# A change to a kernel

A Trainium2 kernel in Tile. Each change is traced through the code before it is run; then its result is given, and at the end why.

## The reference

~~~python
import numpy as np
def setup_inputs():
    B, H, S = (2, 8, 2112)
    max_rel = 16
    return {'logits': np.random.randn(B, H, S, S).astype(np.float32), 'rel_bias': np.random.randn(H, 2 * max_rel + 1).astype(np.float32)}
def reference(logits, rel_bias):
    B, H, S, _ = logits.shape
    max_rel = 16
    pos = np.arange(S)
    rel = pos[:, None] - pos[None, :]
    rel_clipped = np.clip(rel, -max_rel, max_rel) + max_rel
    bias = rel_bias[:, rel_clipped].copy()
    logits = logits + bias[None, :, :, :]
    logits = logits - logits.max(axis=-1, keepdims=True)
    exp = np.exp(logits)
    return (exp / exp.sum(axis=-1, keepdims=True)).astype(np.float32)
import numpy as _np_drawn
_drawn = setup_inputs
def setup_inputs():
    _np_drawn.random.seed(92544728)
    return _drawn()
~~~

## The kernel

This version passes the check below.

~~~python
from contextlib import ExitStack
import concourse.bass as bass
import concourse.tile as tile
from concourse import bass_utils, mybir
from concourse._compat import with_exitstack
FP32 = mybir.dt.float32
I32 = mybir.dt.int32
ACTF = mybir.ActivationFunctionType
ALU = mybir.AluOpType
ENG = mybir.EngineType
@with_exitstack
def kernel_body(
    ctx: ExitStack,
    tc: tile.TileContext,
    logits: bass.AP,
    rel_bias: bass.AP,
    out: bass.AP,
):
    nc = tc.nc
    P = 128
    B, H, S, S2 = logits.shape
    assert S == S2
    MR = 16
    W = 2 * MR + 1
    NB = S // W
    K = H // 2
    assert NB * W == S and 2 * NB == P and H % 2 == 0
    FW = S + W - 1
    BIG = 3.0e38
    NBUF = 4
    SIZES = [6, 5, 6, 5, 6, 5]
    R = max(SIZES)
    assert sum(SIZES) == W
    CH = [(b, sum(SIZES[:i]), r) for b in range(B) for i, r in enumerate(SIZES)]
    NT = len(CH)
    assert NT % NBUF == 0
    io = ctx.enter_context(tc.tile_pool(name="io", bufs=1))
    X = [io.tile([P, R * S], FP32, tag=f"X{b}", name=f"X{b}") for b in range(NBUF)]
    F = io.tile([P, FW], FP32, tag="F", name="F")
    rbP = io.tile([P, H // 2, W], FP32, tag="rbP", name="rbP")
    rbK = io.tile([P, W], FP32, tag="rbK", name="rbK")
    rest = io.tile([P, NB], FP32, tag="rest", name="rest")
    nmax = io.tile([P, NBUF * R], FP32, tag="nmax", name="nmax")
    tot = io.tile([P, NBUF * R], FP32, tag="tot", name="tot")
    rec = io.tile([P, NBUF * R], FP32, tag="rec", name="rec")
    ps = ctx.enter_context(tc.tile_pool(name="ps", bufs=1, space=bass.MemoryType.PSUM))
    Z = ps.tile([P, 512], FP32, tag="Z", name="Z")
    eq, lt, gt = (Z[:, i * NB : (i + 1) * NB] for i in range(3))
    def view(t, offset, dims):
        return bass.AP(tensor=t.tensor, offset=t.offset + offset, ap=[[list(t.ap[0])[0], P]] + dims)
    def rows(t, k, m, s0, n):
        b, j, r = CH[m]
        return bass.AP(
            tensor=t.tensor,
            offset=t.offset + (b * H * S + j + s0) * S + k * (2 * S * S),
            ap=[[W * S, P], [1, n * S]],
        )
    with tc.tile_critical(no_gpsimd_drain=True):
        ld = [nc.alloc_semaphore(f"ld{b}") for b in range(NBUF)]
        st = [nc.alloc_semaphore(f"st{b}") for b in range(NBUF)]
        added = nc.alloc_semaphore("added")
        expd = nc.alloc_semaphore("expd")
        scaled = nc.alloc_semaphore("scaled")
        scaledA = nc.alloc_semaphore("scaledA")
        inv = nc.alloc_semaphore("inv")
        invA = nc.alloc_semaphore("invA")
        rb = nc.alloc_semaphore("rb")
        idx = nc.alloc_semaphore("idx")
        dve = nc.alloc_semaphore("dve")
        def take(eng, sem, n):
            eng.wait_ge(sem, n).then_inc(sem, -n)
        def load(k, m):
            b, r = m % NBUF, CH[m][2]
            nc.sync.dma_start(out=X[b][:, 0 : r * S], in_=rows(logits, k, m, 0, r)).then_inc(ld[b], 16)
        def store(k, m, s0=0, n=None):
            b, n = m % NBUF, n or CH[m][2]
            if s0 < DV:
                take(nc.sync, scaled, DV)
            if s0 + n > DV:
                take(nc.sync, scaledA, s0 + n - DV)
            nc.sync.dma_start(
                out=rows(out, k, m, s0, n), in_=X[b][:, s0 * S : (s0 + n) * S]
            ).then_inc(st[b], 16)
        for m in range(NBUF):
            load(0, m)
        rbB = view(F, 0, [[1, H * W]])
        nc.scalar.dma_start(
            out=rbB,
            in_=bass.AP(tensor=rel_bias.tensor, offset=rel_bias.offset, ap=[[0, P], [1, H * W]]),
        ).then_inc(rb, 16)
        for p0 in (0, NB):
            nc.gpsimd.iota(
                F[p0 : p0 + NB, H * W : H * W + NB], pattern=[[-1, NB]], base=0,
                channel_multiplier=1, allow_small_or_imprecise_dtypes=True,
            ).then_inc(idx, 1)
        v = nc.vector
        done = [0]
        def then(ins):
            done[0] += 1
            ins.then_inc(dve, 1)
        def settle():
            take(v, dve, done[0])
            done[0] = 0
        v.wait_ge(idx, 2)
        iq = F[:, H * W : H * W + NB]
        for m, op in ((eq, ALU.is_equal), (lt, ALU.is_gt), (gt, ALU.is_lt)):
            then(v.tensor_scalar(out=m, in0=iq, scalar1=0.0, scalar2=None, op0=op))
        v.wait_ge(rb, 16)
        for h in range(2):
            p = slice(h * NB, (h + 1) * NB)
            src = bass.AP(tensor=F.tensor, offset=F[p].offset + h * W,
                          ap=[[list(F.ap[0])[0], NB], [2 * W, K], [1, W]])
            then(v.tensor_copy(out=rbP[p], in_=src))
        settle()
        def strip(k):
            then(v.tensor_copy(out=rbK[:, :], in_=rbP[:, bass.ds(k, 1), :]))
            settle()
            low, high = rbK[:, W - 1 : W], rbK[:, 0:1]
            blocks = view(F, MR, [[W, NB], [1, W]])
            then(v.tensor_tensor(out=blocks, in0=view(eq, 0, [[1, NB], [0, W]]),
                                 in1=view(rbK, W - 1, [[0, NB], [-1, W]]), op=ALU.mult))
            then(v.tensor_scalar(out=rest, in0=lt, scalar1=low, scalar2=None, op0=ALU.mult))
            then(v.tensor_copy(out=F[:, 0:MR], in_=low.to_broadcast([P, MR])))
            then(v.tensor_copy(out=F[:, FW - MR : FW], in_=high.to_broadcast([P, MR])))
            settle()
            then(v.scalar_tensor_tensor(out=rest, in0=gt, scalar=high, in1=rest, op0=ALU.mult, op1=ALU.add))
            settle()
            then(v.tensor_tensor(out=blocks, in0=blocks, in1=view(rest, 0, [[1, NB], [0, W]]), op=ALU.add))
            settle()
        def row(m, i):
            return X[m % NBUF][:, i * S : (i + 1) * S]
        def col(t, m, i, n=1):
            c = m % NBUF * R + i
            return t[:, c : c + n]
        DV = 3
        def add(m):
            take(v, ld[m % NBUF], 16)
            j, r = CH[m][1:]
            for i in range(r):
                v.tensor_tensor_reduce(
                    out=row(m, i), in0=row(m, i), in1=F[:, W - 1 - j - i : W - 1 - j - i + S],
                    scale=-1.0, scalar=BIG, op0=ALU.add, op1=ALU.min, accum_out=col(nmax, m, i),
                ).then_inc(added, 1)
        def exps(m):
            for i in range(CH[m][2]):
                take(nc.scalar, added, 1)
                nc.scalar.activation(
                    out=row(m, i), in_=row(m, i), func=ACTF.Exp, scale=-1.0, bias=col(nmax, m, i),
                    accum_out=col(tot, m, i),
                ).then_inc(expd, 1)
        def scale(m):
            r = CH[m][2]
            take(v, expd, r)
            v.reciprocal(out=col(rec, m, 0, r), in_=col(tot, m, 0, r)).then_inc(inv, 1)
            v.wait_ge(inv, 1).then_inc(inv, -1)
            v.sem_inc(invA, 1)
            for i in range(DV):
                v.tensor_scalar_mul(out=row(m, i), in0=row(m, i), scalar1=col(rec, m, i)).then_inc(scaled, 1)
        def scale_rest(m):
            take(nc.scalar, invA, 1)
            for i in range(DV, CH[m][2]):
                nc.scalar.activation(
                    out=row(m, i), in_=row(m, i), func=ACTF.Copy, scale=col(rec, m, i),
                ).then_inc(scaledA, 1)
        with nc.Fori(0, K, 1, engines=[ENG.DVE]) as k:
            strip(k)
            for m in range(NT):
                add(m)
                scale(m)
        with nc.Fori(0, K, 1, engines=[ENG.Activation]):
            for m in range(NT):
                exps(m)
                scale_rest(m)
        def turn(k, first, stop):
            for n in range(first, stop):
                store(k + n // NT, n % NT)
                take(nc.sync, st[(n - 1) % NBUF], 16)
                load(k + (n + 3) // NT, (n + 3) % NT)
        store(0, 0)
        with nc.Fori(0, K - 1, 1, engines=[ENG.SP]) as k:
            turn(k, 1, NT + 1)
        turn(K - 1, 1, NT - 3)
        for m in range(NT - 3, NT - 1):
            store(K - 1, m)
        r = CH[NT - 1][2]
        store(K - 1, NT - 1, 0, DV)
        store(K - 1, NT - 1, DV, r - DV)
        for b in range(NBUF):
            take(nc.sync, st[b], 32 if b == (NT - 1) % NBUF else 16)
_INS = ['logits', 'rel_bias']
_OUTS = [((2, 8, 2112, 2112), 'float32')]
def kernel(**inputs):
    import numpy as _np
    import concourse.bacc as _bacc
    import concourse.tile as _tile
    from concourse import mybir as _mybir
    from concourse.bass_utils import run_bass_kernel_spmd as _run
    nc = _bacc.Bacc("TRN2", target_bir_lowering=False, num_devices=1)
    arrays, args = {}, []
    for name in _INS:
        a = _np.ascontiguousarray(inputs[name])
        if a.dtype.kind in "iu":
            a = a.astype(_np.int64)
        arrays[f"in_{name}_dram"] = a
        args.append(nc.dram_tensor(f"in_{name}_dram", a.shape, _mybir.dt.from_np(a.dtype), kind="ExternalInput").ap())
    for i, (shape, dtype) in enumerate(_OUTS):
        dt = _mybir.dt.from_np(_np.dtype(dtype))
        args.append(nc.dram_tensor(f"out_{i}_dram", shape, dt, kind="ExternalOutput").ap())
    with _tile.TileContext(nc) as tc:
        kernel_body(tc, *args)
    r = _run(nc, [arrays], core_ids=[0])
    got = tuple(r.results[0][f"out_{i}_dram"] for i in range(len(_OUTS)))
    return got[0]
~~~

## The check

Each version is built for the chip and then run in the instruction-level simulator with its race detector on. The run must end, and the outputs must be finite and agree with the reference within bounds. A version can fail by a data race, a semaphore race, a deadlock, NaN or inf, wrong values, a read of memory that it has not written, or a refusal by the build. The simulator fills memory that was never written with NaN and refuses most reads of bytes that still belong to an earlier tile. Tile gives a tile its slot at its first write; tiles of one tag take their slots in the order in which the code first writes them, while other ready work may be reordered; a deadlock over slots is found when the kernel is built. The race detector takes semaphore waits and drains, with what follows from them, as order. Queue order serves between TensorE's matmuls and transposes, except in the row-tile case below; on another engine it does not order a compute instruction's write after an earlier compute instruction's read, whatever the distance. It also counts as data races, when nothing orders them, two engines on one PSUM bank and 32-partition quadrant, reads included; two matmuls from different row tiles of one tiling mode into one bank and quadrant; and two Pool instructions in which different Q7 cores both read or both write the same 16 partitions, the cores being counted from each operand's start partition. A wait on an engine's compute instruction covers its earlier compute instructions. Most reads of SBUF or PSUM bytes last written under another tensor's name are refused, padding included.

## Change 1, to the kernel above

~~~diff
--- before.py
+++ after.py
@@ -65,6 +65,7 @@
         inv = nc.alloc_semaphore("inv")
         invA = nc.alloc_semaphore("invA")
         rb = nc.alloc_semaphore("rb")
+        zero = nc.alloc_semaphore("zero")
         idx = nc.alloc_semaphore("idx")
         dve = nc.alloc_semaphore("dve")
         def take(eng, sem, n):
@@ -83,10 +84,13 @@
             ).then_inc(st[b], 16)
         for m in range(NBUF):
             load(0, m)
-        rbB = view(F, 0, [[1, H * W]])
+        Q = 32
+        step = list(F.ap[0])[0]
+        nc.vector.memset(F[:, 0 : H * W], 0.0).then_inc(zero, 1)
+        nc.scalar.wait_ge(zero, 1)
         nc.scalar.dma_start(
-            out=rbB,
-            in_=bass.AP(tensor=rel_bias.tensor, offset=rel_bias.offset, ap=[[0, P], [1, H * W]]),
+            out=bass.AP(tensor=F.tensor, offset=F.offset, ap=[[Q * step, P // Q], [1, H * W]]),
+            in_=bass.AP(tensor=rel_bias.tensor, offset=rel_bias.offset, ap=[[0, P // Q], [1, H * W]]),
         ).then_inc(rb, 16)
         for p0 in (0, NB):
             nc.gpsimd.iota(
@@ -106,6 +110,8 @@
         for m, op in ((eq, ALU.is_equal), (lt, ALU.is_gt), (gt, ALU.is_lt)):
             then(v.tensor_scalar(out=m, in0=iq, scalar1=0.0, scalar2=None, op0=op))
         v.wait_ge(rb, 16)
+        then(v.stream_shuffle(out=F[:, 0 : H * W], in_=F[:, 0 : H * W], mask=[0] * Q))
+        settle()
         for h in range(2):
             p = slice(h * NB, (h + 1) * NB)
             src = bass.AP(tensor=F.tensor, offset=F[p].offset + h * W,
~~~

### Trace

1. The diff, hunk by hunk.
- Hunk 1: new semaphore `zero`.
- Hunk 2: `rbB` goes; `Q = 32`, `step`; a VectorE memset of `F[:, 0:264]` (H*W = 8*33 = 264) increments `zero`; ScalarE waits on it; the `rel_bias` DMA writes 4 partitions of `F` in place of 128 and still increments `rb` by 16.
- Hunk 3: an in-place `stream_shuffle` on `F[:, 0:264]` with `mask=[0]*32`, counted on `dve`, then a new `settle()`.

2. Is the memset ordered before the DMA that overwrites part of it? The increment sits on the memset itself: `nc.vector.memset(...).then_inc(zero, 1)`. `nc.scalar.wait_ge(zero, 1)` stands before `dma_start` on the issuing queue. `zero` goes 0 to 1 once, outside every loop, with one waiter, so the wait has one way of being met. The memset is fp32 into SBUF, legal for VectorE.

3. Does the memset meet the iotas? They write `F[p0:p0+64, 264:328]`; the memset ends at column 263. The columns are disjoint. The next VectorE instructions, the three `tensor_scalar`, read `iq` (264..327) after `v.wait_ge(idx, 2)` and write `Z` columns 0..191. None touches the memset's bytes.

4. Can the new wait close a cycle? The memset is VectorE's first instruction in the section and waits on no semaphore. Chain: memset, `zero`, DMA issue on ScalarE, `rb`, `v.wait_ge(rb, 16)`. ScalarE reaches `take(nc.scalar, added, 1)` only after issuing the DMA, so nothing points backwards.

5. Where does the DMA land? `step` is one row of `F` in elements, as `view` uses it. The pattern `[[32*step, 4], [1, 264]]` names partitions 0, 32, 64, 96, columns 0..263; the last start is 96 < 128. The source `[[0, 4], [1, 264]]` repeats the 264 values of `rel_bias` four times. Is a step of 32 rows in dim 0 legal? The Trainium skill, "SBUF — State Buffer", states the one-row step for compute-engine operands. The Trainium skill, "DMA: Bandwidth & Descriptors", says a DMA takes its partition from dim 0, warns of partition steps in later dims, and allows a repeating source. Here the partition step is in dim 0 and the later dim is unit-step within the row. Whether the builder accepts a 32-row stride there, the Trainium skill does not say. That stays an open risk, not a shown fault.

6. Does `rb` still mean completion? The same DMA page gives k as the largest value up to 16 dividing both slowest dims: k = 4. The sequencer posts 12 at once and four engines post 1 each after their data. The wait is for the full 16, and only this DMA uses `rb`.

7. What does the shuffle read, and is it ordered? It covers 128 partitions by 264 columns. Partitions 0, 32, 64, 96 hold DMA data, the others the memset's zeros, all written under `F`. Both writers precede it by semaphores: memset to `zero` to DMA to `rb` to `v.wait_ge(rb, 16)`. This chain also orders the shuffle's write after the memset's write on the same engine without leaning on queue order.

8. Are the values right? A mask of 32 zeros is a 32-way permutation taking lane 0 for each lane of a group, so partition p receives partition 32*(p//32): 5 from 0, 40 from 32, 70 from 64, 127 from 96. Each source holds the whole table, so every partition ends as the old broadcast left it. Does working in place spoil the source? Lane 0 maps to itself, so the source rows keep their values. The single input and the output both start at partition 0 in SBUF.

9. The `dve` count. `done` is 3 after the masks, 4 after the shuffle; the new `settle()` waits for 4 and subtracts 4, giving 0. All four increments are needed to reach 4. The two `rbP` copies raise it to 2 and the old `settle()` now takes 2 instead of 5. `done` is 0 entering `strip`. The copies read columns h*33 + 66k + 0..32, highest 33+198+32 = 263, after the new `settle()`, which closes the read after the shuffle's write.

10. Later overwrites. `strip(0)` writes `F` columns 0..2143 after the second `settle()`, which covers the `rbP` copies and the earlier mask reads of `iq`. Trips k = 1..3 take the table from `rbP`. No tile is added.

11. Weighing. No race, cycle, unwritten read or changed value was found. The riskiest new access is the shuffle on bytes written by the memset and the DMA, closed by `v.wait_ge(rb, 16)` behind `nc.scalar.wait_ge(zero, 1)`, with the new `settle()` after it. The remaining doubt is a build refusal of the strided destination or of the in-place shuffle, which the printed lines do not show. The forecast is a pass.

Verdict before the run: it passes the check (chance of passing: 77 in 100).

### Result

The version passed the check. It also gave the right result on a Trainium2 chip.

## Why change 1 passed

A near version read memory that it had not written, or went out of bounds:

~~~text
RuntimeError: Attempt to read data for sbuf tensor F_62 (id: 10) accessed memory that's partially uninitialized
~~~

From that version to this one:

~~~diff
--- before.py
+++ after.py
@@ -66,4 +66,5 @@
         invA = nc.alloc_semaphore("invA")
         rb = nc.alloc_semaphore("rb")
+        zero = nc.alloc_semaphore("zero")
         idx = nc.alloc_semaphore("idx")
         dve = nc.alloc_semaphore("dve")
@@ -86,4 +87,6 @@
         Q = 32
         step = list(F.ap[0])[0]
+        nc.vector.memset(F[:, 0 : H * W], 0.0).then_inc(zero, 1)
+        nc.scalar.wait_ge(zero, 1)
         nc.scalar.dma_start(
             out=bass.AP(tensor=F.tensor, offset=F.offset, ap=[[Q * step, P // Q], [1, H * W]]),
~~~

The most fragile place is `v.stream_shuffle(out=F[:, 0 : H * W], in_=F[:, 0 : H * W], mask=[0] * Q)`. Its input names 128 partitions by 264 columns, while the narrowed DMA writes only partitions 0, 32, 64 and 96. The other 124 are read before any `strip` writes them.

The deciding rule comes from the check: a version can fail by a read of memory that it has not written. The near version had no memset and stopped with "sbuf tensor F_62 ... partially uninitialized". The message names no instruction; the shuffle is likely the reader, being the first to touch those bytes. The refusal then covers the whole operand, although the mask selects only written partitions. In the original kernel the broadcast DMA filled all `P` partitions.

`nc.vector.memset(F[:, 0 : H * W], 0.0)` writes those bytes under `F`. It also covers the four DMA rows, so `nc.scalar.wait_ge(zero, 1)` keeps the zeros ahead of the table, and `v.wait_ge(rb, 16)` carries that order to the shuffle. The memset without the `zero` wait is not run. Whether the near version would give wrong values on a chip is also not run; the mask never selects the zeros.

The trace in hindsight. The forecast was right. Step 7 decided it: it listed a writer under `F` for all 128 partitions of the shuffle's input and traced the chain `zero`, DMA, `rb`. Step 5 left the 32-row partition stride of the DMA destination open; the build accepted it and the chip gave the right result. Step 8 assumed, without a printed definition, that the mask acts within each group of 32 partitions and that the in-place form is safe; the correct outputs in the simulator and on the chip show that every partition received the part of the table that it uses and that the in-place form kept it for this mask and shape. As the four source rows are equal, the outputs do not show which of them each partition received.

To carry over. When a full-partition load is narrowed and a `stream_shuffle` spreads the data, check that every partition of the shuffle's input operand has a writer, including those the mask never selects. A fill added for that purpose on another engine than the one that issues the DMA needs a semaphore wait ahead of the DMA that overwrites part of it.
